# A change to a kernel

A Trainium2 kernel in Tile for eight cores. Each change is traced through the code before it is run; then its result is given, and at the end why.

## The inputs

From the reference program:

~~~python
D_MODEL = 1024
BATCH = 1
SEQ = 256
DEPTH = 2
HEAD_DIM = 64
RET_HEADS = 4
RET_DIM = RET_HEADS * HEAD_DIM
SSD_HEADS = 8
SSD_HEAD_DIM = 64
SSD_INNER = SSD_HEADS * SSD_HEAD_DIM
SSD_GROUPS = 2
SSD_STATE = 64
SSD_CONV = 4
SSD_CONV_DIM = SSD_INNER + 2 * SSD_GROUPS * SSD_STATE
SB_HEADS = 4
SB_DIM = SB_HEADS * HEAD_DIM
D_MIX = RET_DIM + SSD_INNER + SB_DIM
IN_SPLITS = (RET_DIM, RET_DIM, RET_DIM, RET_DIM, SSD_INNER, SSD_CONV_DIM, SSD_HEADS, SB_DIM, SB_DIM, SB_DIM)
D_IN = 4 * RET_DIM + SSD_INNER + SSD_CONV_DIM + SSD_HEADS + 3 * SB_DIM
CHUNK = 128
Q_BLOCK = 128
D_FF = 3584
N_EXPERTS = 8
TOP_K = 2
ROPE_BASE = 10000.0
EPS = 1e-6
N_DENSE = (DEPTH + 1) // 2
N_MOE = DEPTH // 2
kernel_name = 'hybrid_retention_ssd_stickbreaking_moe'
_drawn_inputs = setup_float32
def setup_float32(seed: int = 0) -> dict:
    key = jax.random.key(0)
    ks = jax.random.split(key, 20)
    f32 = jnp.float32
    nrm = lambda k, shape, fan: jax.random.normal(k, shape, f32) * (fan ** -0.5)
    gain = lambda k, shape: 1.0 + 0.02 * jax.random.normal(k, shape, f32)
    dt = jnp.exp(jax.random.uniform(ks[6], (DEPTH, SSD_HEADS), f32) * (math.log(0.1) - math.log(0.001)) + math.log(0.001))
    return {
        'x': jax.random.normal(ks[0], (BATCH, SEQ, D_MODEL), f32),
        'norm1_w': gain(ks[1], (DEPTH, D_MODEL)),
        'w_in': nrm(ks[2], (DEPTH, D_MODEL, D_IN), D_MODEL),
        'ret_norm_w': gain(ks[3], (DEPTH, RET_DIM)),
        'ssd_conv_w': nrm(ks[4], (DEPTH, SSD_CONV, SSD_CONV_DIM), SSD_CONV),
        'ssd_conv_b': 0.01 * jax.random.normal(ks[5], (DEPTH, SSD_CONV_DIM), f32),
        'ssd_dt_bias': dt + jnp.log(-jnp.expm1(-dt)),
        'ssd_a_log': jnp.log(jax.random.uniform(ks[7], (DEPTH, SSD_HEADS), f32, 1.0, 16.0)),
        'ssd_d': gain(ks[8], (DEPTH, SSD_HEADS)),
        'ssd_norm_w': gain(ks[9], (DEPTH, SSD_INNER)),
        'w_out': nrm(ks[10], (DEPTH, D_MIX, D_MODEL), D_MIX),
        'norm2_w': gain(ks[11], (DEPTH, D_MODEL)),
        'ffn_w_gate': nrm(ks[12], (N_DENSE, D_MODEL, D_FF), D_MODEL),
        'ffn_w_up': nrm(ks[13], (N_DENSE, D_MODEL, D_FF), D_MODEL),
        'ffn_w_down': nrm(ks[14], (N_DENSE, D_FF, D_MODEL), D_FF),
        'moe_router': nrm(ks[15], (N_MOE, D_MODEL, N_EXPERTS), D_MODEL),
        'moe_w_gate': nrm(ks[16], (N_MOE, N_EXPERTS, D_MODEL, D_FF), D_MODEL),
        'moe_w_up': nrm(ks[17], (N_MOE, N_EXPERTS, D_MODEL, D_FF), D_MODEL),
        'moe_w_down': nrm(ks[18], (N_MOE, N_EXPERTS, D_FF, D_MODEL), D_FF),
        'final_norm_w': gain(ks[19], (D_MODEL,)),
    }
def setup_float32(seed=0):
    import zlib
    import numpy as np
    out = dict(_drawn_inputs(seed))
    spreads = {}
    factors = {'ret_norm_w': 3.046, 'ssd_conv_b': 3.13, 'ssd_d': 3.156, 'final_norm_w': 2.837}
    for name, (base, spread) in spreads.items():
        noise = np.random.default_rng([zlib.crc32(name.encode()), seed]).standard_normal(out[name].shape)
        drawn = base * np.exp(spread * noise) if base else spread * noise
        out[name] = jnp.asarray(drawn.astype(out[name].dtype))
    for name, factor in factors.items():
        out[name] = (out[name] * factor).astype(out[name].dtype)
    return out
def setup_inputs():
    return {k: jnp.asarray(v).astype(jnp.bfloat16) for k, v in setup_float32(0).items()}
~~~

## The kernel

This version passes the check below. Parts that the changes do not touch are left out, as marked.

~~~python
import ml_dtypes
import numpy as np
import concourse.bass as bass
from concourse import mybir
AF = mybir.ActivationFunctionType
OP = mybir.AluOpType
AX = mybir.AxisListType
BF = mybir.dt.bfloat16
F32 = mybir.dt.float32
I32 = mybir.dt.int32
EIGHT = ("core_a", "core_b", "hbm")
EPS = 1e-6
NEG = -1e30
CAP = 128
NBUF = 14
EXPLN = "natural_log_exp_and_others"
SILU = "silu_and_others"
def input_shard_spec():
    return {
        "norm2_w": (None, EIGHT),
        "ret_norm_w": (None, ("core_a", "core_b")),
        "ssd_dt_bias": (None, EIGHT),
# ... lines 23 to 60 left out
def kernel(tc, ins, outs):
# ... lines 62 to 71 left out
    with tc.sbuf_pool(name="cst", bufs=1) as cst, tc.sbuf_pool(name="wbig", bufs=1) as wb, \
            tc.sbuf_pool(name="wk", bufs=1) as wk, tc.psum_pool(name="ps", bufs=1) as pp:
        TAGS = {"A": 4, "B": 2, "C": 1, "W": 1}
        cyc = [0]
        def ps(cols=512, dt=F32, tag=None):
            if tag is None:
                tag = "AAAABBC"[cyc[0] % 7]
                cyc[0] += 1
            return pp.tile([128, cols], dt, name="ps" + tag, tag=tag, bufs=TAGS[tag])
        def wt(shape, dt, name, tag=None, bufs=1):
            return wk.tile(shape, dt, name=name, tag=tag or name, bufs=bufs)
        def cs(shape, dt, name, tag=None):
            return cst.tile(shape, dt, name=name, tag=tag or name, bufs=1)
        def PRE(name):
            tc.keep_in_program_order(nc.scalar.preload_act_table_set(name))
# ... lines 87 to 89 left out
        nc.scalar.dma_start(out=stn[:], in_=ins["norm1_w"][0].rearrange("(k p) -> k p", p=128))
        xtok = wt([128, 2, 1024], BF, "xtok", "P1")
        for b in range(2):
            nc.sync.dma_start(out=xtok[:, b, :], in_=ins["x"][0][b * 128:(b + 1) * 128, :])
        PRE(EXPLN)
        pct = cs([128, 16], F32, "pct")
        w_in = ins["w_in"]
        WD = [[], []]
        trig = cs([128, 256], F32, "trig")
        half_ = 2312 * blk + 64 * hq
        def load_win(l):
            src = w_in[l].rearrange("(k p) e -> p k e", p=128)
            wa = wb.tile([128, 2, 8, 256], BF, name=f"wa_{l}", tag="wbuf", bufs=NBUF)
            wc = wb.tile([128, 4096], BF, name=f"wc_{l}", tag="wbuf", bufs=NBUF)
            w1, wqk = wa[:, 0], wa[:, 1]
            wv = wc[:, 0:2048].rearrange("p (k c) -> p k c", k=8)
            e = nc.sync
            rec = WD[l].append
            def ld(dst, src_):
                rec(e.dma_start(out=dst, in_=src_))
            ld(wv[:, :, 64:65], src[:, :, bass.ds(2304 + pid, 1)])
            ld(wv[:, :, 0:64], src[:, :, bass.ds(512 + half_, 64)])
            ld(w1[:, :, 192:256], src[:, :, bass.ds(1536 + 64 * pid, 64)])
            ld(w1[:, :, 128:192], src[:, :, bass.ds(2176 + 64 * grp, 64)])
            if l == 0:
                for (c0, r0, off) in CV:
                    e.dma_start(out=st_[r0:r0 + 8, c0:c0 + 64], in_=cvw[:, :, bass.ds(off, 64)].rearrange("l k c -> (l k) c"))
            ld(wv[:, :, 128:192], src[:, :, bass.ds(2048 + 64 * grp, 64)])
            ld(wqk[:, :, 128:192], src[:, :, bass.ds(256 + half_, 64)])
            if l == 0:
                e.dma_start(out=pct[:], in_=pc_d[bass.ds(pid, 1)].rearrange("o p f -> p (o f)"))
                e.dma_start(out=trig[:], in_=tr_d[bass.ds(pid, 1)].rearrange("o p f -> p (o f)"))
            ld(wqk[:, :, 0:64], src[:, :, bass.ds(half_, 64)])
            ld(w1[:, :, 0:64], src[:, :, bass.ds(768 + 64 * hq, 64)])
            ld(w1[:, :, 64:128], src[:, :, bass.ds(1024 + 64 * pid, 64)])
            for a in (128, 0):
                nc.gpsimd.tensor_copy(wqk[:, :, a + 64:a + 96], wqk[:, :, a + 32:a + 64])
# ... lines 127 to 134 left out
        CV = ((64, 23, 64 * pid), (0, 23, 640 + 64 * grp), (0, 13, 512 + 64 * grp))
        for (c0, r0, off) in CV:
            nc.gpsimd.dma_start(out=st_[r0 + 8:r0 + 10, c0:c0 + 64], in_=cvb[:, bass.ds(off, 64)])
        W = [load_win(0)]
# ... lines 139 to 153 left out
        WOD = [[], []]
        def load_wout(l):
            wo = cs([128, 8, 128], BF, f"wo_{l}")
            s = ins["w_out"][l]
            WOD[l].append(nc.sync.dma_start(out=wo[64:128, :, :], in_=s[256:768, :].rearrange("(r p) d -> p r d", p=64)))
            WOD[l].append(nc.sync.dma_start(out=wo[0:64, 0:4, :], in_=s[0:256, :].rearrange("(r p) d -> p r d", p=64)))
            WOD[l].append(nc.sync.dma_start(out=wo[0:64, 4:8, :], in_=s[768:1024, :].rearrange("(r p) d -> p r d", p=64)))
            return wo
        def load_gu(tag, src, cols):
            t = wb.tile([128, 8, 512], BF, name=tag, tag="wbuf", bufs=NBUF)
            s = src.rearrange("(k p) f -> p k f", p=128)
            for q in range(4):
                PF.append(nc.sync.dma_start(out=t[:, 2 * q:2 * q + 2, 0:cols], in_=s[:, 2 * q:2 * q + 2, 0:cols]))
            return t
        def load_dn(src, rows):
            t = wb.tile([128, 4, 1024], BF, name="wd", tag="wbuf", bufs=NBUF)
            nf = rows // 128
            for q in range(nf):
                PF.append(nc.sync.dma_start(out=t[:, q, :], in_=src[q * 128:(q + 1) * 128, :]))
            if rows % 128:
                PF.append(nc.sync.dma_start(out=t[0:rows % 128, nf, :], in_=src[nf * 128:rows, :]))
            return t
        stl = cs([8, 128], BF, "stl")
        nc.sync.dma_start(out=stl[3:5, 0:64], in_=ins["ret_norm_w"][:, :])
        nc.sync.dma_start(out=stl[3:5, 64:128], in_=ins["ssd_norm_w"][:, :])
        nc.sync.dma_start(out=stl[1:3, :], in_=ins["norm2_w"][:, :])
        nc.sync.dma_start(out=stl[0:1, :], in_=ins["norm1_w"][1:2, bass.ds(128 * pid, 128)])
        WO = [load_wout(0)]
        PF = []
        FG = load_gu("wg", ins["ffn_w_gate"][0], 448)
        nc.sync.dma_start(out=FG[:, :, 448:512], in_=ins["ffn_w_up"][0].rearrange("(k p) f -> p k f", p=128)[:, :, 384:448])
        FU = load_gu("wu", ins["ffn_w_up"][0], 384)
        FD0 = len(PF)
        FD = load_dn(ins["ffn_w_down"][0], 448)
        FD1 = len(PF)
        WO.append(load_wout(1))
        MG, MU, MD = [], [], []
# ... lines 191 to 196 left out
        rt_b = cs([128, 8], BF, "rt_b")
        rare = [nc.sync.dma_start(out=rt_b[:], in_=ins["moe_router"][0])]
        fnw = cs([128, 128], BF, "fnw")
        rare.append(nc.sync.dma_start(out=fnw[:], in_=ins["final_norm_w"][:].partition_broadcast(128)))
        n2row = cs([128, 128], BF, "n2row")
        rare.append(nc.sync.dma_start(out=n2row[:], in_=ins["norm2_w"][1].partition_broadcast(128)))
        rtr = cs([128, 8], F32, "rtr")
        SYNC = mybir.DependencyInfo(mybir.DependencyClass.Sync, mybir.DependencyReason.DATA)
        nxt = [FD1 + 2]
        def gate(dmas, ins_):
            for d in dmas:
                tc.add_manual_dep(d.ins, ins_.ins.name, SYNC, reason="load window")
        def window(n, ins_):
            gate(PF[nxt[0]:nxt[0] + n], ins_)
            nxt[0] += n
# ... lines 212 to 214 left out
        def warm(n):
            for _ in range(n):
                i = nc.tensor.matmul(pw[:, 0:512], lhsT=identb, rhs=wmt[:], start=True, stop=True)
                tc.keep_in_program_order(i)
        def pow_rstd(out, in_):
            nc.scalar.activation(out, in_, AF.Ln, bias=epsb[0:out.shape[0], :])
            nc.scalar.activation(out, out, AF.Exp, scale=-0.5)
        def halves(x, n, tag):
            h = wt([128, 2, n], BF, tag)
            nc.vector.tensor_copy(h[:, 0, :], x)
            nc.vector.tensor_tensor(out=h[:, 1, :], in0=x, in1=h[:, 0, :], op=OP.subtract)
            return h
        def spread(p, h, col, c0):
            for q in range(2):
                nc.tensor.matmul(p[:, c0:c0 + 128], lhsT=h[:, q, col:col + 1].to_broadcast([128, 128]), rhs=identb, start=(q == 0), stop=(q == 1))
        def bcast(h, tag, ptag=None):
            p = ps(tag=ptag)
            for i in range(2):
                spread(p, h, i, i * 128)
            sb = wt([128, 256], F32, tag)
            nc.scalar.copy(sb[:], p[:, 0:256])
            return sb
# ... lines 237 to 243 left out
        def exchange(out_t, in_t, a2a=False):
            kw = {"rearrange": "R p S f -> S p R f"} if a2a else {"repeat": "R p f -> S p R f"}
            xn_[0] += 1
            with tc.collective(replica_groups=G8, shared_outs=[out_t], sems=1, stream=f"x{xn_[0]}") as cc:
                (r,) = cc.sems
                inc = cc.remote_dma_broadcast_einops(out_t, in_t, remote_sem=r, **kw)
                cc.wait_inc(r, inc, acquire=[out_t])
        def stats(gat, n, hs=(0, 1)):
            if n not in RS:
                RS[n] = (wt([128, 2], F32, f"ss{n}"), wt([128, 2], F32, f"rs{n}"))
            ss, rs = RS[n]
            v = gat[:, :, :, 128:130].bitcast(F32)
            c = slice(hs[0], hs[-1] + 1)
            nc.vector.tensor_reduce(out=ss[:, c], in_=v[:, c].rearrange("p b r o -> p b (r o)"), op=OP.add, axis=AX.X)
            pow_rstd(rs[:, c], ss[:, c])
            return rs
        RS = {}
        def ssq_pay(sq, scale_col, lo, hi, dst, ptag=None):
            p = ps(tag=ptag)
            for b in range(2):
                nc.tensor.matmul(p[:, b:b + 1], lhsT=sq[lo:hi, b * 128:(b + 1) * 128], rhs=scale_col[lo:hi, :], start=True, stop=True)
            return nc.vector.tensor_copy(dst, p[:, 0:2])
# ... lines 266 to 272 left out
        with tc.manual_schedule(engines={mybir.EngineType.PE, mybir.EngineType.DVE, mybir.EngineType.Activation}):
# ... lines 274 to 280 left out
            for k in (0, 1, 2, 6, 3, 4, 7, 5):
# ... lines 282 to 286 left out
                else:
                    nc.scalar.mul(xT0[:, k, 0:256], p[:, 0:256], n1f[:, k:k + 1])
            for _ in range(4):
                nc.tensor.matmul(pw[:, 0:512], lhsT=identb, rhs=wmt[:], start=True, stop=True)
# ... lines 291 to 307 left out
        ee = cs([128, 512], F32, "ee")
        def cmp(e, out, op, mul=1.0):
            e.tensor_scalar(out=out, in0=iota[:], scalar1=pidx[:, 0:1], scalar2=mul, op0=op, op1=OP.mult)
        nc.vector.tensor_copy(pidx[:], idb[:, 256:257])
        nc.vector.tensor_copy(iota[:], iotab)
# ... lines 313 to 329 left out
        def decay():
            nc.scalar.activation(dec[:, 0:128], far[:, 0:128], AF.Exp, scale=lgam, bias=dbias2[:, 0:1])
            nc.scalar.activation(dec[:, 128:256], far[:, 128:256], AF.Exp, scale=lgam, bias=dbias)
            nc.gpsimd.tensor_copy(dec[:, 256:384], dec[:, 0:128])
            cmp(nc.gpsimd, striub[:], OP.is_gt)
# ... lines 335 to 342 left out
        def conv_rows():
            pprm = ps(1024, BF, tag="B")
            nc.tensor.transpose(pprm[:, 0:64], st_[:, :], identb[0:64, 0:64])
            nc.vector.tensor_copy(prm[:], pprm[:, 0:64])
        def conv_diag1(k):
            nc.vector.tensor_scalar(out=dg1[0][:, k, :], in0=identb[0:64, 0:64], scalar1=prm[0:64, 13 + k:14 + k], scalar2=None, op0=OP.mult)
        def conv_diag():
            for k in range(4):
                nc.scalar.mul(dg2[0][:, k, :], identb, prm[:, 23 + k:24 + k])
        def conv_rest():
            nc.vector.tensor_scalar(out=dgd[0][64:128, :], in0=identb[64:128, 64:128], scalar1=sc[64:128, 2, 0:1], scalar2=None, op0=OP.mult)
            nc.vector.tensor_scalar(out=ncb1[:, 0, :], in0=prm[:, 21:23], scalar1=-1.0, scalar2=None, op0=OP.mult)
            nc.vector.tensor_scalar(out=ncb1[:, 1, :], in0=prm[:, 31:33], scalar1=-1.0, scalar2=None, op0=OP.mult)
        def own_x():
            for b in range(2):
                nc.tensor.matmul(pw[:, 128 + b * 128:256 + b * 128], lhsT=xtok[:, b, bass.ds(128 * pid, 128)], rhs=identb, start=True, stop=True)
            return nc.scalar.copy, (xres[:], pw[:, 128:384])
        def late_params():
            nc.tensor.matmul(pw[:, 0:5], lhsT=stl[0:5, :], rhs=identb[0:5, 0:5], start=True, stop=True)
        def mixer(l, xs, xb, rs, xres):
            w1, wqk, wv = W[l]
            V, A, T, G = nc.vector, nc.scalar, nc.tensor, nc.gpsimd
            mm = dict(skip_group_check=True)
            def proj(wt_, c0, m=128, tag=None):
                p = ps(tag=tag)
                for k in range(8):
                    T.matmul(p[0:m, 0:256], lhsT=wt_[:, k, c0:c0 + m], rhs=xs(k), start=(k == 0), stop=(k == 7))
                return p
# ... lines 371 to 405 left out
            def scores(p, start):
                T.matmul(p[:, 0:256], lhsT=kk[:, 0:128], rhs=qa[:], start=start, stop=True, **mm)
                T.matmul(p[:, 256:384], lhsT=kk[:, 128:256], rhs=qa[:, 128:256], start=False, stop=True, **mm)
            def weigh(p, v, w, lo=0, first=True):
                T.matmul(p[lo:lo + 64, 0:256], lhsT=v[:, 0, :], rhs=w[:, 0:256], start=first, stop=False, **mm)
                T.matmul(p[lo:lo + 64, 128:256], lhsT=v[:, 1, :], rhs=w[:, 256:384], start=False, stop=True, **mm)
            def fill(n):
                for _ in range(n):
                    T.matmul(pw[:, 128:512], lhsT=identb, rhs=wmt[:, 0:384], start=True, stop=True)
# ... lines 415 to 628 left out
        with tc.manual_schedule(engines={mybir.EngineType.PE, mybir.EngineType.DVE, mybir.EngineType.Activation}):
            pd = [ps(tag="A") for _ in range(4)]
            rs1 = stats(h1, 1)
            rh1 = halves(rs1[:], 2, "rh1")
            nc.scalar.preload_act_table_set(SILU)
# ... lines 634 to 652 left out
            def ffn_down(j):
                m = 128 if j < 3 else 64
                for d in range(8):
                    nc.tensor.matmul(pd[d // 2][:, (d % 2) * 256:(d % 2) * 256 + 256], lhsT=FD[0:m, j, d * 128:(d + 1) * 128], rhs=act[0:m, j, :],
                                     start=(j == 3 and d % 2 == 0), stop=(j == 2), skip_group_check=True)
# ... lines 658 to 662 left out
            for j in range(3):
                ffn_down(j)
        fpay = wt([128, 8, 256], BF, "fpay", "P1")
        for q in range(4):
            dst = fpay[:, 2 * q:2 * q + 2, :]
            src = pd[q][:, :].rearrange("p (a t) -> p a t", a=2)
            if q % 2:
                rin = nc.vector.tensor_copy(dst, src)
            else:
                nc.scalar.copy(dst, src)
        window(4, rin)
        warm(8)
# ... lines 675 to 686 left out
        h2 = send_x(x2, n1o, 2)
        rs2 = stats(h2, 2)
        x3 = mixer(1, lambda k: h2[:, :, k, 0:128], lambda k, b: h2[:, b, k, 0:128], rs2, x2)
        sq = wt([128, 256], BF, "sqx")
# ... lines 691 to 717 left out
        V, A, T, G = nc.vector, nc.scalar, nc.tensor, nc.gpsimd
# ... lines 719 to 737 left out
        with tc.manual_schedule(engines={mybir.EngineType.PE, mybir.EngineType.DVE, mybir.EngineType.Activation}):
# ... lines 739 to 750 left out
            T.matmul(pq[:, 2:3], lhsT=onesb[:], rhs=msko[:, 1:2], start=False, stop=True)
            V.tensor_tensor(out=mskb[:], in0=lgr, in1=top[:, :, 1:2].to_broadcast([128, 2, 8]), op=OP.is_ge)
            V.scalar_tensor_tensor(out=poso[:], in0=pq[:, 0:2], scalar=1.0, in1=msko[:], op0=OP.add, op1=OP.mult)
            V.tensor_scalar(out=cnt[:], in0=pq[:, 2:3], scalar1=float(CAP), scalar2=32.0, op0=OP.min, op1=OP.max)
            for b in range(2):
                V.tensor_scalar(out=oh[:, b, :], in0=iota[:], scalar1=poso[:, b:b + 1], scalar2=rs3[:, b:b + 1], op0=OP.is_equal, op1=OP.mult)
            T.matmul(pq[:, 16:24], lhsT=striub[:], rhs=mskb[:, 0, :], start=True, stop=True)
            T.matmul(pq[:, 24:32], lhsT=striub[:], rhs=mskb[:, 1, :], start=True, stop=False)
            T.matmul(pq[:, 24:32], lhsT=onesb[:], rhs=mskb[:, 0, :], start=False, stop=True)
            T.matmul(pq[:, 32:40], lhsT=onesb[:], rhs=mskb[:, 0, :], start=True, stop=False)
            T.matmul(pq[:, 32:40], lhsT=onesb[:], rhs=mskb[:, 1, :], start=False, stop=True)
            for _ in range(2):
                T.matmul(pw[:, 0:512], lhsT=identb, rhs=wmt[:], start=True, stop=True)
            nreg = nc.values_load(cnt[0:1, 0:1], engines=[mybir.EngineType.PE], min_val=32, max_val=CAP)
            sr = nc.tensor.shape_register(0)
            nc.tensor.move_shape([sr], [[(1, nreg)]])
            for q in range(2):
                for b in range(2):
                    for k in range(4 * q, 4 * q + 4):
                        T.matmul(pg[q][:, (k % 4) * CAP:(k % 4 + 1) * CAP].shape_from_register(sr), lhsT=mgx[:, k, b * 128:(b + 1) * 128],
                                 rhs=oh[:, b, :].shape_from_register(sr), start=(b == 0 and k % 4 == 0), stop=(b == 1),
                                 skip_group_check=True)
                if q:
                    for _ in range(2):
                        T.matmul(pw[:, 0:512], lhsT=identb, rhs=wmt[:], start=True, stop=True)
                dst = hg[:, 4 * q:4 * q + 4, :]
                src = pg[q][:, :].rearrange("p (k s) -> p k s", k=4)
                if q:
                    A.copy(dst, src)
                else:
                    V.tensor_copy(dst, src)
            V.scalar_tensor_tensor(out=posb[:], in0=pq[:, 16:32].rearrange("p (b e) -> p b e", b=2), scalar=1.0, in1=mskb[:], op0=OP.add, op1=OP.mult)
            V.tensor_reduce(out=cmx[:], in_=pq[:, 32:40], op=OP.max, axis=AX.X)
            V.tensor_tensor(out=g2_[:], in0=top[:, :, 1], in1=top[:, :, 0], op=OP.subtract)
            V.tensor_tensor(out=le[:], in0=le[:], in1=top[:, :, 0], op=OP.subtract)
            V.tensor_tensor(out=le[:], in0=le[:], in1=rs3[:], op=OP.mult)
            V.tensor_tensor(out=g2_[:], in0=g2_[:], in1=rs3[:], op=OP.mult)
            A.activation(ge[:], le[:], AF.Exp)
            A.activation(g2_[:], g2_[:], AF.Exp)
            A.preload_act_table_set(SILU)
            V.tensor_scalar(out=g2_[:], in0=g2_[:], scalar1=1.0, scalar2=None, op0=OP.add)
            V.reciprocal(g2_[:], g2_[:])
            V.tensor_tensor(out=ge[:], in0=ge[:], in1=g2_[:], op=OP.mult)
            V.tensor_copy(geh[:, 0, :], ge[:])
            V.tensor_tensor(out=geh[:, 1, :], in0=ge[:], in1=geh[:, 0, :], op=OP.subtract)
            for b in range(2):
                V.tensor_scalar(out=ohu[:, b, :], in0=iota[:], scalar1=poso[:, b:b + 1], scalar2=None, op0=OP.is_equal)
        S = wt([128, 8, 256], BF, "S")
        def gate_up(c):
            for (pt_, wt_) in ((pg[c % 2], MG[c]), (pu[c % 2], MU[c])):
                for j in range(4):
                    for k in range(8):
                        nc.tensor.matmul(pt_[:, j * CAP:(j + 1) * CAP].shape_from_register(sr), lhsT=wt_[:, k, j * 128:(j + 1) * 128],
                                         rhs=hg[:, k, :].shape_from_register(sr), start=(k == 0), stop=(k == 7))
            ma = wt([128, 512], F32, "ma", bufs=2)
            am = wt([128, 4, CAP], BF, "am", bufs=3)
            nc.scalar.activation(ma[:], pg[c % 2][:], AF.Silu)
            nc.vector.tensor_tensor(out=am[:].rearrange("p j s -> p (j s)"), in0=pu[c % 2][:], in1=ma[:], op=OP.mult)
            return am
        def down(c, am):
            jd = [(j, d) for j in range(4) for d in range(8)] if c < 6 else [(j, d) for d in range(8) for j in range(4)]
            for j, d in jd:
                    nc.tensor.matmul(yT[d // 4][:, (d % 4) * CAP:(d % 4 + 1) * CAP].shape_from_register(sr), lhsT=MD[c][:, j, d * 128:(d + 1) * 128],
                                     rhs=am[:, j, :].shape_from_register(sr), start=(c == 0 and j == 0 and d % 4 == 0), stop=(c == 6 and j == 3), skip_group_check=True)
        def build_s(q):
            p = ps(tag="C")
            for e in range(2):
                for b in range(2):
                    nc.tensor.matmul(p[:, (2 * e + b) * 128:(2 * e + b + 1) * 128], lhsT=posb[:, b, 2 * q + e:2 * q + e + 1].to_broadcast([128, 128]),
                                     rhs=identb, start=True, stop=True)
            nc.vector.tensor_scalar(out=S[:, 2 * q:2 * q + 2, :].rearrange("p e t -> p (e t)"), in0=p[:], scalar1=pidx[:, 0:1], scalar2=None, op0=OP.is_equal)
        def second_pass():
            pos2 = wt([128, 2], F32, "pos2")
            nc.vector.tensor_scalar(out=pos2[:], in0=poso[:], scalar1=-float(CAP), scalar2=None, op0=OP.add)
            oh2 = wt([128, 2, CAP], BF, "oh")
            ohu2 = wt([128, 2, CAP], BF, "ohu")
            for b in range(2):
                nc.vector.tensor_scalar(out=ohu2[:, b, :], in0=iota[:], scalar1=pos2[:, b:b + 1], scalar2=None, op0=OP.is_equal)
                nc.vector.tensor_scalar(out=oh2[:, b, :], in0=ohu2[:, b, :], scalar1=rs3[:, b:b + 1], scalar2=None, op0=OP.mult)
            hg2 = wt([128, 8, CAP], BF, "hg")
            for k in range(8):
                p = ps(tag="C")
                for b in range(2):
                    nc.tensor.matmul(p[:, 0:CAP], lhsT=mgx[:, k, b * 128:(b + 1) * 128], rhs=oh2[:, b, :], start=(b == 0), stop=(b == 1))
                nc.vector.tensor_copy(hg2[:, k, :], p[:, 0:CAP])
            p = ps(tag="C")
            for b in range(2):
                for q in range(2):
                    nc.tensor.matmul(p[:, 0:1], lhsT=ohu2[:, b, :], rhs=geh[:, q, b:b + 1], start=(b == 0 and q == 0), stop=(b == 1 and q == 1))
            gsl2 = wt([128, 1], F32, "gslot")
            nc.vector.tensor_copy(gsl2[:], p[:, 0:1])
            PRE(SILU)
            yac = wt([128, 8 * CAP], F32, "yac", "P1")
            nc.vector.memset(yac[:], 0.0)
            with tc.For_i(0, 3584, 512) as f0:
                wg = wb.tile([128, 8, 512], BF, name="wg", tag="wbuf", bufs=NBUF)
                wu = wb.tile([128, 8, 512], BF, name="wu", tag="wbuf", bufs=NBUF)
                wd = wb.tile([128, 4, 1024], BF, name="wd", tag="wbuf", bufs=NBUF)
                for t_, nm in ((wg, "moe_w_gate"), (wu, "moe_w_up")):
                    nc.sync.dma_start(out=t_[:], in_=ins[nm][0, 0].rearrange("(k p) f -> p k f", p=128)[:, :, bass.ds(f0, 512)])
                nc.sync.dma_start(out=wd[:], in_=ins["moe_w_down"][0, 0][bass.ds(f0, 512), :].rearrange("(f p) d -> p f d", p=128))
                pg2, pu2 = ps(tag="B"), ps(tag="B")
                for pt_, wt_ in ((pg2, wg), (pu2, wu)):
                    for j in range(4):
                        for k in range(8):
                            nc.tensor.matmul(pt_[:, j * CAP:(j + 1) * CAP], lhsT=wt_[:, k, j * 128:(j + 1) * 128], rhs=hg2[:, k, :],
                                             start=(k == 0), stop=(k == 7))
                ma = wt([128, 512], F32, "ma", bufs=2)
                am = wt([128, 4, CAP], BF, "am", bufs=3)
                nc.scalar.activation(ma[:], pg2[:], AF.Silu)
                nc.vector.tensor_tensor(out=am[:].rearrange("p j s -> p (j s)"), in0=pu2[:], in1=ma[:], op=OP.mult)
                y2 = [ps(tag="A"), ps(tag="A")]
                for d in range(8):
                    for j in range(4):
                        nc.tensor.matmul(y2[d // 4][:, (d % 4) * CAP:(d % 4 + 1) * CAP], lhsT=wd[:, j, d * 128:(d + 1) * 128], rhs=am[:, j, :],
                                         start=(j == 0), stop=(j == 3))
                for hf in range(2):
                    v = yac[:, hf * 512:(hf + 1) * 512]
                    nc.vector.tensor_tensor(out=v, in0=v, in1=y2[hf][:], op=OP.add)
            yTs2 = wt([128, 8, CAP], BF, "yTs", "J2")
            ypay2 = wt([128, 8, 128], BF, "ypay", "gb")
            for hf in range(2):
                nc.vector.tensor_copy(yTs2[:, 4 * hf:4 * hf + 4, :], yac[:, hf * 512:(hf + 1) * 512].rearrange("p (d s) -> p d s", d=4))
                p = ps(1024, BF, tag="B")
                for d in range(4):
                    nc.tensor.transpose(p[:, d * 128:(d + 1) * 128], yTs2[:, 4 * hf + d, :], identb)
                nc.vector.tensor_scalar(out=ypay2[:, 4 * hf:4 * hf + 4, :], in0=p[:, 0:512].rearrange("p (d s) -> p d s", d=4),
                                        scalar1=gsl2[:, 0:1], scalar2=None, op0=OP.mult)
            S2_ = wt([128, 8, 256], BF, "S2_", "E0")
            pid2 = wt([128, 1], F32, "pid2")
            nc.vector.tensor_scalar(out=pid2[:], in0=pidx[:], scalar1=float(CAP), scalar2=None, op0=OP.add)
            for q in range(4):
                p = ps(tag="C")
                for e in range(2):
                    for b in range(2):
                        nc.tensor.matmul(p[:, (2 * e + b) * 128:(2 * e + b + 1) * 128], lhsT=posb[:, b, 2 * q + e:2 * q + e + 1].to_broadcast([128, 128]),
                                         rhs=identb, start=True, stop=True)
                nc.vector.tensor_scalar(out=S2_[:, 2 * q:2 * q + 2, :].rearrange("p e t -> p (e t)"), in0=p[:], scalar1=pid2[:, 0:1], scalar2=None, op0=OP.is_equal)
            yrec2 = wt([128, 8, 128], BF, "yrec2", "gw2")
            exchange(yrec2[:], ypay2[:], a2a=True)
            p = ps(tag="C")
            for b in range(2):
                for e in range(8):
                    nc.tensor.matmul(p[:, b * 128:(b + 1) * 128], lhsT=S2_[:, e, b * 128:(b + 1) * 128], rhs=yrec2[:, e, :], start=(e == 0), stop=(e == 7))
            xm = nc.scalar.copy(x3t[:], p[:, 0:256])
            gate([nc.scalar.preload_act_table_set(EXPLN)], xm)
            nc.vector.tensor_tensor(out=x4[:], in0=x4[:], in1=x3t[:], op=OP.add)
        prev = None
        for c in range(7):
            am = gate_up(c)
            if c == 0:
                pgs = ps(tag="C")
                for b in range(2):
                    for q in range(2):
                        nc.tensor.matmul(pgs[:, 0:1], lhsT=ohu[:, b, :], rhs=geh[:, q, b:b + 1], start=(b == 0 and q == 0), stop=(b == 1 and q == 1))
                nc.vector.tensor_copy(gslot[:], pgs[:, 0:1])
            if c < 2:
                build_s(c)
            if prev is not None:
                down(c - 1, prev)
            prev = am
        down(6, prev)
        yTs = wt([128, 8, CAP], BF, "yTs", "J2")
        ypay = wt([128, 8, 128], BF, "ypay", "gb")
        with tc.manual_schedule(engines={mybir.EngineType.PE, mybir.EngineType.DVE, mybir.EngineType.Activation}):
            nc.vector.tensor_copy(yTs[:, 0:4, :], yT[0][:].rearrange("p (d s) -> p d s", d=4))
            nc.scalar.copy(yTs[:, 4:8, :], yT[1][:].rearrange("p (d s) -> p d s", d=4))
            for hf in range(2):
                p = ps(1024, BF, tag="A")
                for d in range(4):
                    nc.tensor.transpose(p[:, d * 128:(d + 1) * 128], yTs[:, 4 * hf + d, :], identb)
                ym = nc.vector.tensor_scalar(out=ypay[:, 4 * hf:4 * hf + 4, :], in0=p[:, 0:512].rearrange("p (d s) -> p d s", d=4),
                                             scalar1=gslot[:, 0:1], scalar2=None, op0=OP.mult)
            for q in range(2, 4):
                build_s(q)
        warm(2)
        yrec = wt([128, 8, 128], BF, "yrec")
        exchange(yrec[:], ypay[:], a2a=True)
        many = nc.values_load(cmx[0:1, 0:1], min_val=0, max_val=256)
        x4 = wt([128, 256], F32, "x4", "t0")
        ms4 = wt([128, 2], F32, "ms4")
        junk2 = wt([128, 128], BF, "junk2")
        pre = nc.scalar.preload_act_table_set(EXPLN)
        gate([pre], ym)
        pf2 = [ps(tag="A"), ps(tag="A")]
        for b in range(2):
            c_ = slice(b * 128, (b + 1) * 128)
            for e in range(8):
                nc.tensor.matmul(pf2[b][:, 0:128], lhsT=S[:, e, c_], rhs=yrec[:, e, :], start=(e == 0), stop=(e == 7))
            nc.vector.tensor_tensor(out=x4[:, c_], in0=pf2[b][:, 0:128], in1=x3t[:, c_], op=OP.add)
        def send_y():
            for b in range(2):
                c_ = slice(b * 128, (b + 1) * 128)
                epay32 = wt([128, 65], F32, f"epay{b}")
                epay = epay32[:].bitcast(BF)
                nc.scalar.activation(junk2[:], x4[:, c_], AF.Square, scale=1.0 / 32, accum_out=ms4[:, b:b + 1])
                nc.vector.tensor_tensor(out=epay[:, 0:128], in0=x4[:, c_], in1=fnw[:], op=OP.mult)
                nc.vector.tensor_copy(epay[:, 128:130].bitcast(F32), ms4[:, b:b + 1])
                exchange(eg32[:, b], epay32[:])
        eg32 = wt([128, 2, 8, 65], F32, "eg", "E1")
        send_y()
        with tc.If(many > CAP):
            second_pass()
            send_y()
        eg = eg32[:].bitcast(BF)
        yo = wt([128, 2, 8, 128], BF, "yo", "P1")
        for b in range(2):
            rs4 = stats(eg, 4, (b,))
            src = eg[:, b, :, 0:128]
            nc.scalar.mul(yo[:, b, 6:8], src[:, 6:8], rs4[:, b:b + 1])
            nc.vector.tensor_scalar(out=yo[:, b, 0:6], in0=src[:, 0:6], scalar1=rs4[:, b:b + 1], scalar2=None, op0=OP.mult)
            nc.sync.dma_start(out=outs[0][0, b * 128:(b + 1) * 128, :], in_=yo[:, b].rearrange("p r d -> p (r d)"))
~~~

## The check

Each version is built for the chip and then run in the instruction-level simulator with its race detector on. The run must end, and the outputs must be finite and agree with the reference within bounds. A version can fail by a data race, a semaphore race, a deadlock, NaN or inf, wrong values, a read of memory that it has not written, or a refusal by the build. The simulator fills memory that was never written with NaN and refuses most reads of bytes that still belong to an earlier tile. Tile gives a tile its slot at its first write; tiles of one tag take their slots in the order in which the code first writes them, while other ready work may be reordered; a deadlock over slots is found when the kernel is built.

## Change 1, to the kernel above

~~~diff
--- before.py
+++ after.py
@@ -948,15 +948,18 @@
                 nc.vector.tensor_copy(epay[:, 128:130].bitcast(F32), ms4[:, b:b + 1])
                 exchange(eg32[:, b], epay32[:])
         eg32 = wt([128, 2, 8, 65], F32, "eg", "E1")
+        eg = eg32[:].bitcast(BF)
+        yo = wt([128, 2, 8, 128], BF, "yo", "P1")
+        def finish_y():
+            for b in range(2):
+                rs4 = stats(eg, 4, (b,))
+                src = eg[:, b, :, 0:128]
+                nc.scalar.mul(yo[:, b, 6:8], src[:, 6:8], rs4[:, b:b + 1])
+                nc.vector.tensor_scalar(out=yo[:, b, 0:6], in0=src[:, 0:6], scalar1=rs4[:, b:b + 1], scalar2=None, op0=OP.mult)
+                nc.sync.dma_start(out=outs[0][0, b * 128:(b + 1) * 128, :], in_=yo[:, b].rearrange("p r d -> p (r d)"))
         send_y()
+        finish_y()
         with tc.If(many > CAP):
             second_pass()
             send_y()
-        eg = eg32[:].bitcast(BF)
-        yo = wt([128, 2, 8, 128], BF, "yo", "P1")
-        for b in range(2):
-            rs4 = stats(eg, 4, (b,))
-            src = eg[:, b, :, 0:128]
-            nc.scalar.mul(yo[:, b, 6:8], src[:, 6:8], rs4[:, b:b + 1])
-            nc.vector.tensor_scalar(out=yo[:, b, 0:6], in0=src[:, 0:6], scalar1=rs4[:, b:b + 1], scalar2=None, op0=OP.mult)
-            nc.sync.dma_start(out=outs[0][0, b * 128:(b + 1) * 128, :], in_=yo[:, b].rearrange("p r d -> p (r d)"))
+            finish_y()
~~~

### Trace

1. Hunk contents, in diff order.
   - Added before `send_y()`: the view `eg = eg32[:].bitcast(BF)`, and the handle `yo = wt([128, 2, 8, 128], BF, "yo", "P1")`, 2*8*128*2 = 4096 bytes per partition, pool `wk`, tag `P1`.
   - Added: `finish_y()`, holding the old tail: `stats(eg, 4, (b,))`, a ScalarE `mul`, a VectorE `tensor_scalar`, and a sync DMA into `outs[0]`.
   - Added: a call of `finish_y()` after the first `send_y()`, before the `If`.
   - Removed: the tail after the `If`.
   - Added: `finish_y()` at twelve spaces, inside `with tc.If(many > CAP):`, after the second `send_y()`.
   - No PSUM tile, shape or collective is new in itself. The tag `P1`, the tiles `ss4`/`rs4` and the rows of `outs[0]` get new access orders.

2. Output selection. With `many` at most 128, the `If` is skipped and the first `finish_y()` has stored rows 0..127 and 128..255 from `eg32` of the first exchange. With `many` above 128, `second_pass()` adds into `x4`, `send_y()` refills `eg32`, and the second `finish_y()` writes the same rows again. The old tail ran once, after either path. Is the arithmetic the same? Each pass reads `src[:, 0:6]` and `src[:, 6:8]` with `rs4[:, b:b + 1]`, so eight blocks of 128 columns are covered. The values would agree.

3. `ss4` and `rs4`. `if n not in RS:` creates them at the first call, now with n = 4 and hs = (0,). For b = 0, `c = slice(0, 1)`; for b = 1, `c = slice(1, 2)`. Each call writes the column of `ss` and then of `rs` before it reads it. The second `finish_y()` finds n = 4 in `RS` and reuses the same tiles, writing each column again before its read. No column is read unwritten.

4. `eg32` across the two passes. Is the second exchange's write to `eg32[:, b]` ordered after the first `finish_y()` reads? Tile records write-after-read through tile history, and `eg32` is one tile accessed in both places, declared as `shared_outs=[out_t]` and acquired by `cc.wait_inc(r, inc, acquire=[out_t])`. The local reads precede the local `If`. Whether a peer can write here earlier rests on the collective's ready signals, whose builder is not printed; this is left open and the verdict does not lean on it.

5. Activation tables. The first `finish_y()` uses `pow_rstd`, which runs Ln and Exp, and `pre = nc.scalar.preload_act_table_set(EXPLN)` stands before it. Inside the `If`, `PRE(SILU)` is followed by a preload of `EXPLN` that is gated on `xm`, the copy `x3t` receives, and the second `send_y()` and `finish_y()` come after. As the Trainium skill says, `natural_log_exp_and_others` has both exp and ln. No table fault shows.

6. Operands of `finish_y()`. The tiles are SBUF; `yo[:, b, 6:8]` is [128, 2, 128] bf16 and `src[:, 6:8]` matches it; the scalar `rs4[:, b:b + 1]` is a [128, 1] fp32 column. These are the removed lines' operands unchanged, each with its writer now earlier in the text: `eg32` by `exchange`, `rs` by `pow_rstd`. All are legal for VectorE and ScalarE.

7. Tag `P1` in the passing version. Printed users are `xtok`, `fpay`, `yac` and `yo`. `wt` passes `bufs=bufs` with default 1, and none of these calls overrides it, so `P1` has one slot. Order of first writes at the end: `yac` at `nc.vector.memset(yac[:], 0.0)` inside `second_pass()`, last read at the `yTs2` copies; then `yo`, first written after the `If`. Each lifetime closes before the next opens.

8. Tag `P1` after the change. Does `yo` still hold the slot when `yac` asks for it?
   - First `finish_y()`, b = 0: `nc.scalar.mul(yo[:, 0, 6:8], ...)` is the first write of `yo`; the slot is granted to `yo` once `fpay` and any unprinted predecessor are done. b = 1 writes `yo[:, 1]`, and two DMAs read `yo`.
   - Inside the `If`, `second_pass()` runs at trace time as straight Python: `yac = wt([128, 8 * CAP], F32, "yac", "P1")`, 4096 bytes, then the `memset`. It is a different tile of the same tag and needs the one slot.
   - Release of `yo`: one `yo` handle was made by one `wt` call outside `finish_y()`, so the second call writes the same tile, not a fresh one. A tile is released only after all its accessors, and its last accessors are the `mul`, `tensor_scalar` and DMA of the second `finish_y()`, which stand behind the second `send_y()`.

9. Can the cycle open? The second `finish_y()` reads `eg32` from the second `send_y()`, which reads `x4` after `x4 = x4 + x3t`, where `x3t` came from `yrec2`, hence `ypay2`, `yTs2` and `yac`. So `yac` waits for `yo`'s release, `yo`'s release waits for accesses in the second `finish_y()`, and those wait through data for `yac`. Could scheduling write `yac` before `yo`? Tiles of one tag are first written in the order in which the code writes them, and `yo` comes first; the `If` is also a unit after it. Nor does the branch matter: the condition is a run-time value, and the instructions of its body are traced and given slots when the kernel is built.

10. Remaining places. `epay{b}`, `junk2` and `ms4` are written in the same order as earlier, since both `send_y()` calls stood there already. The repeated writes of `outs[0]` would be tracked as write-after-write. Neither fails before the slot cycle.

11. Weighing. The cycle of step 8 and 9 holds on every schedule and needs no data condition; it is met at build time, ahead of any simulation. The open point in step 4 would be met only in a run. The forecast is a deadlock over the single `P1` slot between `yo` and `yac`, found when the kernel is built.

Verdict before the run: it deadlocks (chance of passing: 3 in 100).

### Result

The version deadlocked.

~~~text
concourse.bass_interp.DeadlockException: Deadlock detected!
Tile yac_2317 (needed by I-2318, InstMemset from kernel.py::844) is waiting for a slot of tag 'P1' of pool 'wk' (bufs=1); all of that tag's slots are held by yo_2234.
If the tiles on a line above must be live at the same time, raise bufs= for their tag or give some of them another tag.
Core 0, ins I-2319, BassTileLoopBlock from kernel.py::845 deadlocked waiting for instruction I-2318, InstMemset from kernel.py::844 to complete in instruction I-2319
Core 0, ins I-2445, InstTensorCopy from kernel.py::873 deadlocked waiting for instruction I-2441, InstTensorTensor from kernel.py::869 to complete in instruction I-2445
Core 0, ins I-2445, InstTensorCopy from kernel.py::873 deadlocked waiting for instruction I-2318, InstMemset from kernel.py::844 to complete in instruction I-2445
Core 0, ins I-2447, InstMatmult from kernel.py::876 deadlocked waiting for instruction I-2445, InstTensorCopy from kernel.py::873 to complete in instruction I-2447
Core 0, ins I-2447, InstMatmult from kernel.py::876 deadlocked waiting for instruction I-2371, InstMatmult from kernel.py::856 to start in instruction I-2447
Core 0, ins I-2448, InstMatmult from kernel.py::876 deadlocked waiting for instruction I-2445, InstTensorCopy from kernel.py::873 to complete in instruction I-2448
Core 0, ins I-2448, InstMatmult from kernel.py::876 deadlocked waiting for instruction I-2371, InstMatmult from kernel.py::856 to start in instruction I-2448
Core 0, ins I-2448, InstMatmult from kernel.py::876 deadlocked waiting for instruction I-2447, InstMatmult from kernel.py::876 to start in instruction I-2448
Core 0, ins I-2449, InstMatmult from kernel.py::876 deadlocked waiting for instruction
~~~

## Trying a fix

Steps 8 and 9 found this fault. The message's `yac_2317`, needed by the `memset` I-2318, waits for tag `P1` with bufs=1, held by `yo_2234`. A repair can end that tile's life before `second_pass()`: one `yo` per `finish_y()` call does so without more space.

~~~diff
--- before.py
+++ after.py
@@ -950,6 +950,6 @@
         eg32 = wt([128, 2, 8, 65], F32, "eg", "E1")
         eg = eg32[:].bitcast(BF)
-        yo = wt([128, 2, 8, 128], BF, "yo", "P1")
         def finish_y():
+            yo = wt([128, 2, 8, 128], BF, "yo", "P1")
             for b in range(2):
                 rs4 = stats(eg, 4, (b,))
~~~

The first `yo` is released after its two stores, `yac` then takes `P1`, and the second `yo` is first written after the last read of `yac`. The three lifetimes are disjoint, and the single slot stays 4096 bytes. The remaining risk is what the deadlock hid: the second exchange rewrites `eg32` after local reads, and `outs[0]` is stored again inside the `If`. Both should be ordered by tracked dependencies and ready signals, so a pass is likely. Chance of passing: 86 in 100.

The patched version passed the check.

The pass confirms that one `yo` per call ends the slot cycle: the build completes, and the run shows no race or wrong value. It cures the fault for the check and keeps both `finish_y()` calls, with no added slot space. It does not show whether `many` exceeded `CAP`, so it does not prove the values of the second `finish_y()`. The patched version was not run on a chip.

## Why change 1 failed

The case is decided by Tile's rule that a tile is released only after all its accessors, and that another tile of a one-slot tag cannot be written before that release. The message confirms which tile holds the slot and which waits.

Before the change the same `yo` line was harmless, because `yo` was first written after the `If`, when `yac` was already done.

On a chip. The build stops while the instructions are being ordered, so no program exists and nothing reaches a chip.

The trace in hindsight. The forecast of a deadlock was right. Step 8 decided it, by noting one `wt` call and hence one tile across both calls; step 9 closed the cycle and holds too.

Step 4 left open whether a peer may write `eg32` early, as the ready signals are not printed. The patched version keeps both sends and both `finish_y()` calls, and its pass shows no race reported there; whether the run took the `If` is not shown, so the pass alone does not close that point.

To carry over. When a tail that writes a tile is called both before and inside a block that first writes another tile of the same one-slot tag, check whether each call makes its own tile: a handle made once outside holds the slot until its last use.
